# A change to a kernel

A Trainium2 kernel in raw Bass. Each change is traced through the code before it is run; then its result is given, and at the end why.

## The inputs

From the reference program:

~~~python
D_MODEL = 1024
BATCH = 1
SEQ = 256
DEPTH = 1
D_MIX = 1024
HG_HEADS = 4
HG_KDIM = 128
HG_VDIM = 128
HG_WIDTH = HG_HEADS * HG_VDIM
HG_CHUNK = 64
SW_HEADS = 4
SW_HDIM = 64
SW_WIDTH = SW_HEADS * SW_HDIM
SW_PATTERNS = ((128, 1), (512, 4), (2048, 16))
SW_BLOCK = 128
RK_HEADS = 4
RK_HDIM = 64
RK_WIDTH = RK_HEADS * RK_HDIM
RK_DECAY_LORA = 64
RK_AAA_LORA = 64
RK_MV_LORA = 32
RK_GATE_LORA = 128
RK_GN_EPS = 64e-5
HG_IN = 4 * HG_WIDTH
SW_IN = 3 * SW_WIDTH
RK_IN = 3 * RK_WIDTH + RK_DECAY_LORA + RK_AAA_LORA + RK_GATE_LORA
N_IN = HG_IN + SW_IN + RK_IN
D_FF = 2816
CONV_W = 3
PLE_DIM = 256
NORM_EPS = 1e-6
MEM_LEN = 256
EPS = 1e-6
NEG_INF = -1e30
CONV_WIDTH = 512
CONV_KERNEL = 31
NSA_HEADS = 8
HEAD_DIM = 64
NSA_WIDTH = NSA_HEADS * HEAD_DIM
NSA_KV_GROUPS = 2
HEADS_PER_GROUP = NSA_HEADS // NSA_KV_GROUPS
KV_WIDTH = NSA_KV_GROUPS * HEAD_DIM
MIX_WIDTH = CONV_WIDTH + NSA_WIDTH
ROT_DIM = HEAD_DIM // 4
ROPE_THETA = 500000.0
CMP_BLOCK = 32
CMP_STRIDE = 16
def setup_inputs(seed=0):
    out = dict(first_inputs(seed))
    for name, value in second_inputs(seed + 1).items():
        if name != "x":
            out[name + "_2"] = value
    return out
def setup_inputs(seed=0):
    import zlib
    import numpy as np
    out = dict(_drawn_inputs(seed))
    spreads = {}
    factors = {'norm_mix_g': 3.71,
     'norm_ffn_g': 4.109,
     'norm_ple_g': 8.0,
     'final_norm_g': 2.787,
     'hgrn_gnorm_g': 7.196,
     'rwkv_w2': 8.0,
     'rwkv_a0': 4.623,
     'rwkv_a2': 5.119,
     'rwkv_k_k': 6.656,
     'rwkv_k_a': 4.307,
     'rwkv_ln_w': 8.0,
     'rwkv_ln_b': 8.0,
     'ffn_conv_b': 4.439,
     'mix_norm_g_2': 5.917,
     'conv_dw_b_2': 3.35,
     'conv_ln_g_2': 6.249,
     'conv_ln_b_2': 7.512,
     'cmp_pos_2': 8.0,
     'cmp_b1_2': 8.0,
     'cmp_b2_2': 8.0,
     'mem_q_norm_g_2': 8.0,
     'mem_kv_norm_g_2': 8.0,
     'peer_norm_g_2': 8.0,
     'peer_w_q_2': 4.173,
     'peer_sub_keys_2': 4.145,
     'peer_u_2': 4.582,
     'peer_v_2': 4.157,
     'final_norm_g_2': 2.823}
    for name, (base, spread) in spreads.items():
        noise = np.random.default_rng([zlib.crc32(name.encode()), seed]).standard_normal(out[name].shape)
        drawn = base * np.exp(spread * noise) if base else spread * noise
        out[name] = jnp.asarray(drawn.astype(out[name].dtype))
    for name, factor in factors.items():
        out[name] = (out[name] * factor).astype(out[name].dtype)
    return out
~~~

## The kernel

This version passes the check below. Parts that the changes do not touch are left out, as marked.

~~~python
import concourse.bass as bass
import numpy as np
from concourse import mybir
from contextlib import ExitStack
F32 = mybir.dt.float32
F32R = mybir.dt.float32r
BF16 = mybir.dt.bfloat16
I32 = mybir.dt.int32
U32 = mybir.dt.uint32
ALU = mybir.AluOpType
ACT = mybir.ActivationFunctionType
AX = mybir.AxisListType
P = 128
T = 256
TT = T // P
D = 1024
KD = D // P
CW = 512
UNIT = 1024
UNITS = 4
# ... lines 21 to 30 left out
CONV_K, CONV_T = 31, 4
# ... lines 32 to 42 left out
EARLY_SELECT, EARLY_GATES = 36, 32
EARLY = EARLY_SELECT + EARLY_GATES
# ... lines 45 to 63 left out
for _name, _count in (("w_in feature", 5), ("w_in token", 3), ("mem_k", 2), ("mem_v", 2), ("w_out", 2), ("ffn_up", 11), ("ple_proj, ffn_down", 6),
                      ("ple_gate", 2), ("w_in_2 token", 3), ("w_in_2 feature", 2), ("w_out_2", 2), ("mem_q", 2), ("mem_o", 2), ("peer_q", 4), ("peer early u", EARLY // 4),
                      ("peer early v", EARLY // 4), ("peer", (P - EARLY) // 2 + 1)):
# ... lines 67 to 86 left out
    first = []
# ... lines 88 to 113 left out
class Lane:
    def __init__(self, sem, chained):
        self.sem, self.chained, self.n, self.steps, self.known = sem, chained, 0, [], {}
        self.strand, self.last = "main", {"main": 0}
    def now(self):
        return (self.sem, self.last[self.strand])
    def wait(self, *needs):
        for need in needs:
# ... lines 122 to 124 left out
            if self.known.get(id(sem), 0) < value:
                self.known[id(sem)] = value
                self.steps.append(lambda e, sem=sem, value=value: e.wait_ge(sem, value))
    def do(self, f, *needs, own=None):
# ... lines 129 to 132 left out
        self.last[self.strand] = self.n
        self.steps.append(lambda e: f(e).then_inc(self.sem, 1))
        return self.now()
    def quiet(self, f, *needs):
        self.wait(*needs)
        self.steps.append(f)
    def emit(self, e):
        for step in self.steps:
# ... lines 141 to 147 left out
    def take(self, n=1):
        lo, count = self.range[self.strand]
        turn = self.turn[self.strand]
        if n == 2 and turn % 2:
            turn += 1
        at = lo + turn % count
        assert not self.closed & set(range(at, at + n))
        self.turn[self.strand] = turn + n
        needs = [x for b in range(at, at + n) for x in self.free[b]]
        return at, self.pairs[at // 2][:, at % 2 * 512:(at % 2 + n) * 512], needs
    def release(self, at, n, *tokens):
        for b in range(at, at + n):
            self.free[b] = tokens
def build(nc, stream, cols, rows, consts0, consts1, consts2, x, mem, positions, small_w, cmp_w1, cmp_w2, peer_keys, p_t, out):
    ctx = ExitStack()
    with ctx:
        def sb(name, shape, dt=F32):
            return ctx.enter_context(nc.sbuf_tensor(name, shape, dt))
        def sem(name):
            return ctx.enter_context(nc.semaphore(name))
# ... lines 168 to 174 stand in the diff
        col = sb("col", [P, N_COLS])
        row = sb("row", [P, D])
        ident_iota = sb("ident_iota", [P, 2 * P])
        picks = sb("picks", [P, 3, T])
        ss = sb("ss", [P, 40])
        ident, iota = ident_iota[:, 0:P], ident_iota[:, P:2 * P]
        ps_chunk = [ctx.enter_context(nc.psum_tensor(f"ps_chunk{i}", [P, 1024], F32)) for i in range(2)]
        ps_misc = ctx.enter_context(nc.psum_tensor("ps_misc", [P, 4, 512], F32))
        misc = ps_misc[:, :, :].rearrange("p b n -> p (b n)")
        banks = Banks([ps_chunk[0][:, :], ps_chunk[1][:, :], misc[:, 0:1024], misc[:, 1024:2048]])
        s_w = [sem(f"s_w{i}") for i in range(UNITS)]
        s_hi1, s_hi = sem("s_hi1"), sem("s_hi")
        s_lo1, s_lo = sem("s_lo1"), sem("s_lo")
        s_use1, s_use = sem("s_use1"), sem("s_use")
        s_ev = sem("s_ev")
        s_out = sem("s_out")
        pe = Lane(sem("s_pe"), False)
        dve = Lane(sem("s_dve"), True)
        act = Lane(sem("s_act"), True)
        pool = Lane(sem("s_pool"), True)
# ... lines 195 to 198 left out
        def r(plan, name):
            at, n = plan[name]
            return row[:, at:at + n]
# ... lines 202 to 222 left out
        def fence():
            totals = [lane.now() for lane in work] + [(s_use, UNITS * chunk_at[0]), (s_ev, chunk_at[0])]
# ... lines 225 to 227 left out
        def mm(out, lhsT, rhs, start=True, stop=True):
            return lambda e: e.matmul(out, lhsT, rhs, start=start, stop=stop, skip_group_check=True)
# ... lines 230 to 289 left out
        def feed(e):
            def put(q, u):
                src = stream[u, :, :] if isinstance(u, int) else stream[bass.ds(u, 1), :, :].rearrange("a p n -> p (a n)")
                e.dma_start(raw[q][:, :], src).then_inc(s_w[q], 16)
            for q in range(UNITS):
                put(q, q)
            with e.Fori(1, chunk_at[0]) as i:
                for q in range(UNITS):
                    e.wait_ge(s_lo1, i * UNITS + (q + 1 - UNITS))
                    e.wait_ge(s_lo, i * UNITS + (q + 1 - UNITS))
                    put(q, i * UNITS + q)
        sp.steps.append(feed)
        def over_chunks(lane, first, count, body):
            def run(e):
                n, end = first, first + count
                while n < end and (n == first or n % 2):
                    body(e, n % 2, n, n // 2)
                    n += 1
                pairs = (end - n) // 2
                if pairs > 1:
                    with e.Fori(0, pairs) as i:
                        for slot in range(2):
                            body(e, slot, i * 2 + (n + slot), i + n // 2)
                    n += 2 * pairs
                while n < end:
                    body(e, n % 2, n, n // 2)
                    n += 1
            lane.steps.append(run)
        widths = {STREAM["w_in token"][0] + 2: RK_H * RK_N, STREAM["w_in_2 token"][0] + 1: 280}
        def split_hi(e, q, n, width=CW):
            e.wait_ge(s_w[q], n * 16 + 16)
            for part, used_up, made in ((0, s_use1, s_hi1), (1, s_use, s_hi)):
                if not isinstance(n, int) or UNITS * n + q >= 2:
                    e.wait_ge(used_up, n * UNITS + (q - 1))
                s = slice(part * CW, part * CW + width)
                e.activation(w_hi[q % 2][:, s], raw[q][:, s], ACT.Copy).then_inc(made, 1)
        def split_lo(e, q, n, parts=(0, 1), width=CW):
            for part, high, made in [((0, s_hi1, s_lo1), (1, s_hi, s_lo))[i] for i in parts]:
                e.wait_ge(high, n * UNITS + (q + 1))
                s = slice(part * CW, part * CW + width)
                e.tensor_tensor(w_lo[q % 2][:, s], raw[q][:, s], w_hi[q % 2][:, s].bitcast(F32),
                                ALU.subtract).then_inc(made, 1)
        halves_of_unit = ((0, s_lo1, s_use1), (1, s_lo, s_use))
        split_ahead = [1]
        def split_chunks(first, count, act_hooks=(), dve_hooks=(), more=0, ahead=2, act_lead={}, dve_lead={}):
            begin = split_ahead[0]
            split_ahead[0] = ahead
            for lane, split, hooks, lead in ((act, split_hi, act_hooks, act_lead), (dve, split_lo, dve_hooks, dve_lead)):
# ... lines 338 to 355 left out
                def run(e, body=body, split=split, hooks=hooks):
                    body(e, first, 0, False, begin)
                    n, end = first + 1, first + count + min(more, 1)
                    pairs = (end - n) // 2
                    if pairs > 2:
                        for _ in range(2):
                            body(e, n, (n - 1) % 2, True)
                            n += 1
                        with e.Fori(0, pairs - 1) as i:
                            for s in range(2):
                                body(e, i * 2 + (n + s), (n + s - 1) % 2, True)
                        n += 2 * (pairs - 1)
                    while n < end:
                        body(e, n, (n - 1) % 2, True)
                        n += 1
                    if more:
                        with e.Fori(0, more - 1) as i:
                            body(e, i + n, 0, False)
                    else:
                        for hook in hooks:
                            if hook:
                                hook(e, (n - 1) % 2, n - 1)
                        for q in range(1, ahead):
                            split(e, q, n)
# ... lines 380 to 382 left out
        def product3(e, o, stationary, moving, start, stop, low_x=None):
            for i, (a, b) in enumerate(((0, 0), (1, 0), (0, 1)) if low_x is None else ((0, 0), (0, 1), (1, 0))):
                if i == 2 and low_x is not None:
                    e.wait_ge(*low_x)
                last = e.matmul(o, stationary[a], moving[b], start=start and i == 0, stop=stop and i == 2,
                                skip_group_check=True)
            return last
        def high_x(e, o, w, k, start):
            for i, a in enumerate(w):
                e.matmul(o, a[:, k * P:(k + 1) * P], x_hi[:, k, :], start=start and i == 0, stop=False,
                         skip_group_check=True)
        def low_x(e, o, w, tiles, made):
            for k in tiles:
                e.wait_ge(*made[k][1])
                last = e.matmul(o, w[0][:, k * P:(k + 1) * P], x_lo[:, k, :], start=False, stop=k == KD - 1,
                                skip_group_check=True)
# ... lines 399 to 403 left out
        def multiply(name, token_major, by_k=(), between=None):
# ... lines 405 to 407 left out
            def first_two(e, slot, n):
# ... lines 409 to 415 left out
                for o, w in units:
                    for part, _, used_up in halves_of_unit:
                        low_x(e, o, w, range(4 * part, 4 * part + 4), by_k).then_inc(used_up, 1)
            def last_unit(e, slot, n):
                q = UNITS - 1
                w = (w_hi[q % 2], w_lo[q % 2])
                for t in range(TT):
                    for part, made, used_up in halves_of_unit:
# ... lines 424 to 429 left out
                        if t == TT - 1:
                            last.then_inc(used_up, 1)
# ... lines 432 to 435 left out
            def body(e, slot, n, half):
                room(e, n)
                fresh = isinstance(n, int) and n == first and by_k
                for q in range(UNITS):
# ... lines 440 to 447 left out
                    for part, made, used_up in halves_of_unit:
# ... lines 449 to 463 left out
                        last.then_inc(used_up, 1)
# ... lines 465 to 477 left out
        def woven_products(u, n, q, part, some, token_major, ps, left, x_made=None, tile_end=False):
            width = widths.get(n, CW)
            w = (w_hi[u % 2], w_lo[u % 2])
            _, made, used_up = halves_of_unit[part]
            def run(e):
                e.wait_ge(made, u + 1)
                if token_major:
                    if q == 0 and part == 0 and n:
                        e.wait_ge(*left[some])
                    k = 2 * q + part
                    if x_made:
                        e.wait_ge(*x_made[k][0])
                    last = product3(e, ps[:, some * CW:some * CW + width],
                                    [x[:, k, some * P:(some + 1) * P] for x in (x_hi, x_lo)],
                                    [a[:, part * CW:part * CW + width] for a in w], k == 0, k == KD - 1,
                                    x_made[k][1] if x_made else None)
                else:
                    if q % 2 == 0 and part == 0 and some == 0 and n:
                        e.wait_ge(*left[q // 2])
                    for k in range(4 * part + 2 * some, 4 * part + 2 * some + 2):
                        last = product3(e, ps[:, q * T:(q + 1) * T],
                                        [a[:, k * P:(k + 1) * P] for a in w],
                                        [x[:, k, :] for x in (x_hi, x_lo)], k == 0, k == KD - 1)
                if some:
                    last.then_inc(used_up, 1)
                elif tile_end:
                    last.then_inc(s_tile, 1)
            pe.quiet(run)
        def woven_first_two(u, ps, left, by_k, i):
            units = [(ps[:, q * T:(q + 1) * T], (w_hi[q], w_lo[q])) for q in range(2)]
            def high(e):
# ... lines 509 to 516 left out
            def low(e):
# ... lines 518 to 521 left out
        def woven_first_halves(u, ps, left, by_k, i):
            units = [(ps[:, q * T:(q + 1) * T], (w_hi[q], w_lo[q])) for q in range(2)]
            def high(which, tiles):
                def run(e):
                    if which[0] == 0 and tiles[0] == 0 and u:
                        e.wait_ge(*left)
                    for k in tiles:
                        e.wait_ge(*by_k[k][0])
                        for q in which:
                            o, w = units[q]
                            if k % 4 == 0:
                                e.wait_ge(halves_of_unit[k // 4][1], u + q + 1)
                            high_x(e, o, w, k, k == 0 and q == 0)
                return run
            def low(q, part):
                def run(e):
                    o, w = units[q]
                    low_x(e, o, w, range(4 * part, 4 * part + 4), by_k).then_inc(halves_of_unit[part][2], 1)
# ... lines 540 to 542 left out
        def dense(first, count, token_major, evac, *needs, by_k=(), pairs=1, func=lambda n: ACT.Copy, midway=None,
# ... lines 544 to 550 left out
            def evacuate(u):
                n, q = divmod(u, UNITS)
                width = widths.get(n, CW)
                for b in ((0, 1) if token_major and q == UNITS - 1 else (q // 2,) if not token_major and q % 2 else ()):
                    s = slice(b * CW, b * CW + width)
                    left = (s_eva, s_ev)[b]
                    def run(e, s=s, left=left, **scaled):
                        e.wait_ge(s_use, u + 1)
                        e.activation(evac(n)[:, s], ps_chunk[n % pairs][:, s], func(n), **scaled).then_inc(left, 1)
                    def by_token(e, s=s, left=left):
                        e.wait_ge(s_use, u + 1)
                        e.tensor_tensor(evac(n)[:, s].rearrange("p (k t) -> p k t", t=T),
                                        ps_chunk[n % pairs][:, s].rearrange("p (k t) -> p k t", t=T),
                                        scale[0].unsqueeze(1).broadcast_to([P, CW // T, T]),
                                        ALU.mult).then_inc(s_scaled if func(n) != ACT.Copy else left, 1)
# ... lines 566 to 612 left out
        def dense_again(first, end):
            split_up_to[0], dense_end[0] = UNITS * first + split_ahead[0], UNITS * end + 1
            split_ahead[0] = 1
            pool.wait((s_lo1, split_up_to[0]))
# ... lines 617 to 628 left out
        def copy_hook(first, dst):
            def hook(e, slot, m):
                e.wait_ge(s_use, m * UNITS + UNITS)
                at = m - first
                e.activation(dst(at) if isinstance(at, int) else dst(bass.ds(at, 1)), ps_chunk[slot][:, :],
                             ACT.Copy).then_inc(s_ev, 1)
# ... lines 635 to 743 left out
        def into_x(src, k, gain, needs):
            pieces = [src[:, i * T:(i + 1) * T] for i in range(src.shape[1] // T)]
            high = [act.do(lambda e, i=i, piece=piece: e.activation(x_hi[:, k + i, :], piece, ACT.Copy, scale=gain(k + i)),
# ... lines 747 to 811 left out
        def add_projection(name, by_k=()):
# ... lines 813 to 816 left out
            def add(e, slot, m):
                if m == first:
                    e.wait_ge(s_use, m * UNITS + UNITS)
                    e.tensor_tensor(h[:, :, 0:CW], h[:, :, 0:CW],
                                    ps_chunk[slot][:, :].rearrange("p (t n) -> p t n", t=TT), ALU.add).then_inc(s_ev, 1)
# ... lines 822 to 824 left out
                for t in range(TT):
                    e.wait_ge(*((s_tile, tile), (s_use, m * UNITS + UNITS))[t])
# ... lines 827 to 829 left out
                e.sem_inc(s_ev, 1)
# ... lines 831 to 839 left out
        def woven_projection(name, order, x_parts, needs, gain=None, turn_at=(0, 0)):
# ... lines 841 to 846 left out
            def first_half(e):
                e.wait_ge(s_use, first * UNITS + end_0)
                e.tensor_tensor(h[:, :, 0:CW], h[:, :, 0:CW],
                                ps_chunk[first % 2][:, :].rearrange("p (t n) -> p t n", t=TT), ALU.add).then_inc(s_ev, 1)
# ... lines 851 to 855 left out
            def second_half(e):
# ... lines 857 to 859 left out
                for t in range(TT):
                    e.wait_ge(*((s_tile, tile), (s_use, first * UNITS + 2 * UNITS))[t])
# ... lines 862 to 866 left out
                e.sem_inc(s_ev, 1)
            for i, (chunk, q) in enumerate(order):
# ... lines 869 to 871 left out
                for part, some in ((0, 0), (1, 0), (0, 1), (1, 1)) if last else ((0, 0), (0, 1), (1, 0), (1, 1)):
                    if chunk == 0:
# ... lines 874 to 876 left out
                        pe.wait(*x_parts[q, some])
# ... lines 878 to 923 left out
        def split_second():
            if split_ahead[0] == 1:
                dve.wait((s_lo1, UNITS * chunk_at[0] + 1))
# ... lines 927 to 929 left out
        def second_unit():
            assert split_ahead[0] == 1
            n, split_ahead[0] = chunk_at[0], 2
            def second_low():
                dve.wait((s_lo1, UNITS * n + 1))
# ... lines 935 to 979 left out
        def second_high(e):
            e.wait_ge(s_w[1], 16)
            e.wait_ge(s_hi1, 1)
            e.wait_ge(s_hi, 1)
            for part, made in ((0, s_hi1), (1, s_hi)):
                s = slice(part * CW, (part + 1) * CW)
                e.tensor_copy(w_hi[1][:, s], raw[1][:, s]).then_inc(made, 1)
# ... lines 987 to 1150 left out
        def rwkv():
# ... lines 1152 to 1277 left out
            halves = [slice(0, 4), slice(4, 8)]
# ... lines 1279 to 1420 left out
        def dense_chunks():
            later = {8: lambda: load("k1", lora, small_w), 12: lambda: load("k1", k1, consts1),
# ... lines 1423 to 1465 left out
        dve.wait((s_lo1, dense_end[0]))
# ... lines 1467 to 1469 left out
        def ffn(added):
# ... lines 1471 to 1478 left out
            def newest_tap(e, slot, m):
                i = m - first
                e.wait_ge(s_use, m * UNITS + UNITS)
# ... lines 1482 to 1489 left out
            def older_taps(e, slot, m):
# ... lines 1491 to 1503 left out
                e.sem_inc(s_ev, 1)
# ... lines 1505 to 1510 left out
            def gated(e, slot, m):
                i = m - first
                e.wait_ge(s_silu, i + 1)
                if not isinstance(i, int) or i > 1:
                    e.wait_ge(s_gl, i - 1)
                gv = GV[:, slot, :].rearrange("p (a t) -> p a t", a=2)
                e.tensor_tensor(gv, UC[:, slot, 0:2, :], UC[:, slot, 2:4, :], ALU.mult).then_inc(s_gv, 1)
                e.wait_ge(s_gv, i + 1)
                e.tensor_copy(GT_hi[:, bass.ds(i * 2, 2), :], gv).then_inc(s_gt, 1)
            def low_parts(e):
                def one(i, slot):
                    e.wait_ge(s_gt, i + 1)
                    e.tensor_tensor(GT_lo[:, bass.ds(i * 2, 2), :], GV[:, slot, :].rearrange("p (a t) -> p a t", a=2),
                                    GT_hi[:, bass.ds(i * 2, 2), :].bitcast(F32), ALU.subtract).then_inc(s_gl, 1)
# ... lines 1525 to 1542 left out
        def ffn_down(GT_hi, GT_lo, s_gl, first, count, into_p):
            pe.wait(into_p, *[x for b in range(4, 8) for x in banks.free[b]])
            places["ple"] = cut(2 * D)
            def rows_of(e, u, x, k, out, begin, end):
                for half, made, used_up in halves_of_unit:
# ... lines 1548 to 1551 left out
                    last.then_inc(used_up, 1)
# ... lines 1553 to 1564 left out
            act.wait((s_use, UNITS * first + 2))
# ... lines 1566 to 1572 left out
            dve.wait((s_use1, UNITS * (first + count)))
            sums = [[half_sum(t, 0) for t in range(TT)]]
            dve.wait((s_use, UNITS * (first + count)))
            sums.append([half_sum(t, 1) for t in range(TT)])
            dve.quiet(lambda e: e.sem_inc(s_ev, count), sums[1][-1])
# ... lines 1578 to 1581 left out
        def ple_and_norm(added):
# ... lines 1583 to 1615 left out
            halves = [slice(0, CW), slice(CW, D)]
            def hook(e, slot, m):
                at = m - first
                if at == 0:
                    e.wait_ge(s_use, m * UNITS + UNITS)
# ... lines 1621 to 1625 left out
                    e.sem_inc(s_ev, 1)
            def gated_sum(t):
                def run(e):
                    cols = halves[0]
                    e.wait_ge(s_gate_0, t + 1)
                    e.tensor_tensor(gate[:, t, cols], gate[:, t, cols], ple[:, t, cols], ALU.mult).then_inc(s_ple, 1)
                    e.wait_ge(s_ple, t + 1)
                    e.tensor_tensor(h[:, t, cols], h[:, t, cols], gate[:, t, cols], ALU.add).then_inc(s_ple_sum[t], 1)
                return run
            def first_gains(e, slot, m):
                if m == first:
                    cols = halves[0]
                    for t in range(TT):
                        e.wait_ge(s_ple_sum[t], 1)
                        e.tensor_tensor(xn[:, t, cols], h[:, t, cols], row[:, cols], ALU.mult).then_inc(s_gain, 1)
# ... lines 1641 to 1674 left out
            act.quiet(lambda e: e.sem_inc(s_ev, 1), gate_made[1])
# ... lines 1676 to 1778 left out
        def conv_module(Z2, first, x_parts):
# ... lines 1780 to 1789 left out
            made, summed = [], [None] * CONV_T
            def taps_by_pe():
                used_up = [None, None]
# ... lines 1793 to 1889 left out
        def nsa(Z2, first, causal, seen, seen_add, inv, pos_raw, cmpw1, cmpw2, begin, x_parts):
# ... lines 1891 to 1933 left out
            def queries():
# ... lines 1935 to 1939 left out
                two_pi, high = 2 * np.pi, 6.28125
# ... lines 1941 to 2104 left out
        def memory(added, *ends):
# ... lines 2106 to 2166 left out
            dve.wait((s_lo1, dense_end[0]))
            ends = [lane.now() for lane in work]
            return added_by["mem_o"], *ends
        def peer_select(added, *ends):
# ... lines 2171 to 2180 left out
            AU, BASE = cut(2, T), cut(2, T)
            PK = cut(3, T)
# ... lines 2183 to 2252 left out
            low, lower = BASE[:, 1, :], AU[:, 0, :]
# ... lines 2254 to 2279 left out
            rest = PK[:, 2, :]
# ... lines 2281 to 2297 left out
        s_gel, s_own, s_hih, s_hid = (sem(n) for n in ("s_gel", "s_own", "s_hih", "s_hid"))
        gel = [row[:, s * T:(s + 1) * T] for s in range(4)]
        u_early = UNITS * STREAM["peer early u"][0]
        chunk_early = STREAM["peer early u"][0]
        def u_products(e, b, w, u, tiles, part):
            _, made, used_up = halves_of_unit[part]
            e.wait_ge(made, u + 1)
            for k in tiles:
                last = product3(e, ps_chunk[b][:, 0:T], [a[w][:, k * P:(k + 1) * P] for a in (w_hi, w_lo)],
                                [x[:, k, :] for x in (x_hi, x_lo)], k == 0, k == KD - 1)
            if k % 4 == 3:
                last.then_inc(used_up, 1)
        def bank_left(e, i):
            if not isinstance(i, int) or i > 1:
                e.wait_ge(s_gel, i - 1)
        def early_gelu(e, q, i):
            e.wait_ge(s_use, i + (u_early + 1))
            if not isinstance(i, int) or i > 1:
                e.wait_ge(s_spill[q % 2], (i - q) * 8 + (q // 2) * 16)
            e.activation(gel[q % 2], ps_chunk[q % 2][:, 0:T], ACT.Gelu_apprx_tanh).then_inc(s_gel, 1)
            e.wait_ge(s_gel, i + 1)
            dst = early[i, :, :] if isinstance(i, int) else early[bass.ds(i, 1), :, :].rearrange("a p n -> p (a n)")
            e.dma_start(dst, gel[q % 2]).then_inc(s_spill[q % 2], 16)
# ... lines 2321 to 2323 left out
        def fetch(e, q, c=0):
            i = c * 4 + q
            src = early[i, :, :] if isinstance(i, int) else early[bass.ds(i, 1), :, :].rearrange("a p n -> p (a n)")
            e.dma_start(gel[(q + 2) % 4], src).then_inc(s_back[q % 4], 16)
        def early_rows():
# ... lines 2329 to 2348 left out
            def pool_rows(e):
# ... lines 2350 to 2354 left out
                for q in range(2):
                    split_lo(e, q, chunk_early + EARLY // 4)
            pe.steps.append(lambda e: tensor_rows(e, False))
            pool.wait((s_lo1, u_early + 1), (s_lo, u_early + 1))
            pool.steps.append(pool_rows)
            return activation_rows, tensor_rows
        def peer_gates():
            phase("peer", ("arena", [P, P * T], F32))
            G = places["arena"][:, :].rearrange("p (s n) -> p s n", n=4 * P)
            hot = [xn[:, 0, 512 * s:512 * s + 512].bitcast(BF16).rearrange("p (t q n) -> p t q n", t=4, n=P) for s in range(2)]
            gated_hot = [a.bitcast(BF16).rearrange("p (t q n) -> p t q n", t=4, n=P)
                         for a in (xn[:, 1, 0:768], picks[:, :, :].rearrange("p q n -> p (q n)"))]
            s_hot, s_gated, s_made, s_kept = (sem(n) for n in ("s_hot", "s_gated", "s_made", "s_kept"))
            groups = T // 4
            def loop(e, body):
                for g in range(4):
                    body(e, g, g)
                with e.Fori(1, groups // 4) as i:
                    for g in range(4):
                        body(e, i * 4 + g, g)
            def after(e, s, n, back):
                if not isinstance(n, int) or n >= back:
                    e.wait_ge(s, n - (back - 1))
            def hot_body(e, n, g):
# ... lines 2379 to 2381 left out
                def of_group(a, q):
                    return a.rearrange("p g t q -> p g (t q)")[:, n if isinstance(n, int) else bass.ds(n, 1), :].rearrange(
                        *(("p m -> p m",) if isinstance(n, int) else ("p g m -> p (g m)",))).bitcast(BF16).rearrange(
# ... lines 2385 to 2395 left out
            def made_body(e, n, g):
# ... lines 2397 to 2399 left out
                for i in range(4):
                    for piece in range(3):
                        last = e.matmul(ps_misc[:, g % 2, i * P:(i + 1) * P], hot[g % 2][:, i, 1, :],
                                        gated_hot[g % 2][:, i, piece, :], start=piece == 0, stop=piece == 2)
                last.then_inc(s_made, 1)
            def kept_body(e, n, g):
                e.wait_ge(s_made, n + 1)
                o = G[:, n, :] if isinstance(n, int) else G[:, bass.ds(n, 1), :].rearrange("p a n -> p (a n)")
                e.activation(o, ps_misc[:, g % 2, :], ACT.Copy).then_inc(s_kept, 1)
            def eight_rows(c, group, row):
                for q in range(2 * UNITS):
                    for g in (2 * q, 2 * q + 1):
                        group(c * 16 + g, g % 4)
                    for part in range(2):
                        row(c, q, part)
            def tensor_gates(e):
                def row(c, q, part):
                    i = c * 8 + (EARLY_SELECT + q)
                    if part == 0:
                        bank_left(e, i)
                    u_products(e, q % 2, q % 2, c * 8 + (u_early + EARLY_SELECT + q), range(4 * part, 4 * part + 4), part)
                group = lambda n, g: made_body(e, n, g)
                eight_rows(0, group, row)
                with e.Fori(1, EARLY_GATES // 8) as c:
                    eight_rows(c, group, row)
            def activation_gates(e):
                def row(c, q, part):
                    if part == 0:
                        ahead(e, q % 4, c * 2 + (EARLY_SELECT // 4 + q // 4), None)
                    else:
                        early_gelu(e, q, c * 8 + (EARLY_SELECT + q))
# ... lines 2431 to 2433 left out
                eight_rows(0, group, row)
                with e.Fori(1, EARLY_GATES // 8) as c:
                    eight_rows(c, group, row)
            dve.steps.append(lambda e: loop(e, hot_body))
            pe.steps.append(tensor_gates)
            act.steps.append(activation_gates)
            for lane in work:
                lane.wait((s_kept, groups))
        def peer_experts():
            v_chunk = STREAM["peer early v"][0]
            v0 = UNITS * v_chunk
            first, count = STREAM["peer"]
            chunk_at[0] = first + count
            u0 = UNITS * first
            rest = P - EARLY
            G = places["arena"][:, :].rearrange("p (t i) -> p t i", i=P)
            own = [xn[:, 1, s * T:(s + 1) * T] for s in range(2)]
            s_tile_0 = sem("s_tile_0")
            def v_unit(e, b, w, i, u, begin=False):
                e.wait_ge(s_hid, i + 1)
                for half, made, used_up in halves_of_unit:
                    e.wait_ge(made, u + 1)
                    for t in range(TT):
                        last = product3(e, ps_misc[:, 2 * t + half, :],
# ... lines 2458 to 2477 stand in the diff
                            last.then_inc(s_tile_0, 1)
                    last.then_inc(used_up, 1)
            def gate_row(e, b, slot, i, row_of_i=None):
                at = i if row_of_i is None else row_of_i
                g = G[:, :, at] if isinstance(at, int) else G[:, :, bass.ds(at, 1)].rearrange("p t a -> p (t a)")
                e.tensor_tensor(own[b], gel[slot], g, ALU.mult).then_inc(s_own, 1)
                e.wait_ge(s_own, i + 1)
                e.tensor_copy(hid_hi[:, b, :], own[b]).then_inc(s_hih, 1)
                e.wait_ge(s_hih, i + 1)
                e.tensor_tensor(hid_lo[:, b, :], own[b], hid_hi[:, b, :].bitcast(F32), ALU.subtract).then_inc(s_hid, 1)
            def tensor_early(e):
                def two(c, begin=False):
                    for q in range(2):
                        v_unit(e, q, q, c * 2 + q, c * 2 + (v0 + q), begin=begin and q == 0)
                two(0, True)
                with e.Fori(1, EARLY // 2) as c:
                    two(c)
            def activation_early(e):
                def four(c, end=False):
                    for q in range(UNITS):
                        begin = isinstance(c, int) and c == 0
                        if not (begin and q == 0):
                            split_hi(e, q, c + v_chunk)
                            if not (end and q):
                                e.wait_ge(s_own, c * 4 + q)
                                if begin and q < 3:
                                    e.wait_ge(s_spill[q - 1], EARLY // 2 * 16)
                                fetch(e, q + 1, c)
                four(0)
                with e.Fori(1, EARLY // 4 - 1) as c:
                    four(c)
                four(EARLY // 4 - 1, True)
            def vector_early(e):
                def four(c):
                    for q in range(UNITS):
                        begin = isinstance(c, int)
                        if not begin or q >= 2:
                            e.wait_ge(s_use, c * 4 + (v0 + q - 1))
                        if begin and q < 2:
                            e.wait_ge(s_gel, EARLY - 1 + q)
                            gate_row(e, q, q, q, EARLY - 2 + q)
                            continue
                        e.wait_ge(s_back[(q + 2) % 4], (c * 16 + 16) if q >= 2 else c * 16)
                        gate_row(e, q % 2, q, c * 4 + q, c * 4 + (q - 2))
                        if begin and q == 2:
                            e.wait_ge(s_lo1, v0 + 2)
                            e.wait_ge(s_lo, v0 + 2)
                        split_lo(e, q, c + v_chunk)
# ... lines 2526 to 2586 stand in the diff
            scratch = [[row[:, halves[t]] for t in range(TT)],
                       [xn[:, 1, halves[1]], picks[:, 0:2, :].rearrange("p q n -> p (q n)")]]
            for half in range(2):
                for t in range(TT):
                    squared[half, t] = act.do(lambda e, t=t, half=half: e.activation(
                        scratch[half][t], h[:, t, halves[half]], ACT.Square,
                        accum_out=ss[:, 2 * half + t:2 * half + t + 1]), added[half, t], own=False)
            first_sum = dve.do(lambda e: e.tensor_scalar(ss[:, BIAS:BIAS + TT], ss[:, 0:TT], 1.0 / D, EPS, ALU.mult, ALU.add),
                               squared[0, 0], squared[0, 1])
            gained = [dve.do(lambda e, t=t: e.tensor_tensor(hg[t][:, halves[0]], h[:, t, halves[0]], gain[:, halves[0]],
                                                            ALU.mult), own=False) for t in range(TT)]
            roots = [act.do(lambda e, t=t: e.activation(ss[:, ROOT + t:ROOT + t + 1], ss[:, 2 + t:3 + t], ACT.Sqrt,
                                                        scale=1.0 / D, bias=half_bias(t)), first_sum, squared[1, t], own=False)
                     for t in range(TT)]
            inverse = dve.do(lambda e: e.reciprocal(ss[:, INV:INV + TT], ss[:, ROOT:ROOT + TT]), *roots)
            act.wait(inverse, *gained)
            dve.wait(inverse)
            scaled = []
            for t in range(TT):
                done = act.do(lambda e, t=t: e.activation(hg[t][:, halves[0]], hg[t][:, halves[0]], ACT.Copy,
                                                          scale=ss[:, INV + t:INV + t + 1]), own=False)
                sp.wait(done)
                sp.steps.append(lambda e, t=t: e.dma_start(out[t * P:(t + 1) * P, halves[0]], hg[t][:, halves[0]]).then_inc(
                    s_out, 16))
                done = dve.do(lambda e, t=t: e.scalar_tensor_tensor(
                    out=hg[t][:, halves[1]], in0=h[:, t, halves[1]], scalar=ss[:, INV + t:INV + t + 1],
                    in1=gain[:, halves[1]], op0=ALU.mult, op1=ALU.mult), own=False)
                scaled.append(done)
                sp_out[0] += 32
            for t in range(TT):
                act.quiet(lambda e, t=t: e.dma_start(out[t * P:(t + 1) * P, halves[1]], hg[t][:, halves[1]]).then_inc(
# ... lines 2618 to 2646 left out
def feature_units(w):
    return w.reshape(KD, P, -1, P).transpose(2, 1, 0, 3).reshape(-1, P, UNIT)
# ... lines 2649 to 2655 left out
def lay_out(a):
# ... lines 2657 to 2677 left out
    for name, (first, count) in STREAM.items():
# ... lines 2679 to 2681 left out
    u = a["peer_u_2"][0].reshape(P, P, KD, P).transpose(0, 3, 2, 1).reshape(P, P, UNIT)
    v = a["peer_v_2"][0].reshape(P, P, D)
    peer = stream[UNITS * STREAM["peer early u"][0]:]
    peer[0:EARLY], peer[EARLY:2 * EARLY] = u[:EARLY], np.roll(v[:EARLY], 2, 0)
    rest = peer[2 * EARLY:]
    rest[0:2 * (P - EARLY):2] = u[EARLY:]
# ... lines 2688 to 2732 left out
~~~

## The check

Each version is built for the chip and then run in the instruction-level simulator with its race detector on. The run must end, and the outputs must be finite and agree with the reference within bounds. A version can fail by a data race, a semaphore race, a deadlock, NaN or inf, wrong values, a read of memory that it has not written, or a refusal by the build. The simulator fills memory that was never written with NaN and refuses most reads of bytes that still belong to an earlier tile.

## Change 1, to the kernel above

~~~diff
--- before.py
+++ after.py
@@ -168,7 +168,8 @@
         raw = [sb(f"raw{i}", [P, UNIT]) for i in range(UNITS)]
         w_hi = [sb(f"w_hi{i}", [P, UNIT], F32R) for i in range(2)]
         w_lo = [sb(f"w_lo{i}", [P, UNIT], F32R) for i in range(2)]
-        x_hi, x_lo = sb("x_hi", [P, KD, T], F32R), sb("x_lo", [P, KD, T], F32R)
+        x_both = sb("x_both", [P, 2, KD, T], F32R)
+        x_hi, x_lo = x_both[:, 0, :, :], x_both[:, 1, :, :]
         hid_hi, hid_lo = sb("hid_hi", [P, 2, T], F32R), sb("hid_lo", [P, 2, T], F32R)
         h = sb("h", [P, TT, D])
         xn = sb("xn", [P, TT, D])
@@ -2458,20 +2459,20 @@
                                         [x[:, b, t * P:(t + 1) * P] for x in (hid_hi, hid_lo)],
                                         [a[w][:, half * CW:(half + 1) * CW] for a in (w_hi, w_lo)], begin, False)
                     last.then_inc(used_up, 1)
-            def v_last(e, b, w, i, u):
+            def v_last(e, b, w, i):
                 tokens = [slice(t * P, (t + 1) * P) for t in range(TT)]
                 def times(t, half, x, weights, stop=False):
                     return e.matmul(ps_misc[:, 2 * t + half, :], x[:, b, tokens[t]],
                                     weights[w][:, half * CW:(half + 1) * CW], start=False, stop=stop, skip_group_check=True)
-                for half, high, low, used_up in ((0, s_hi1, s_lo1, s_use1), (1, s_hi, s_lo, s_use)):
+                for half, high, low, used_up in ((0, s_v_high1, s_lo1, s_v_done1), (1, s_v_high, s_lo, s_v_done)):
                     e.wait_ge(s_hih, i + 1)
-                    e.wait_ge(high, u + 1)
+                    e.wait_ge(high, rest)
                     for t in range(TT):
                         times(t, half, hid_hi, w_hi)
                     e.wait_ge(s_hid, i + 1)
                     for t in range(TT):
                         times(t, half, hid_lo, w_hi)
-                    e.wait_ge(low, u + 1)
+                    e.wait_ge(low, u0 + 2 * rest + 2)
                     for t in range(TT):
                         last = times(t, half, hid_hi, w_lo, True)
                         if half and t == 0:
@@ -2526,61 +2527,149 @@
                 four(0)
                 with e.Fori(1, EARLY // 4) as c:
                     four(c)
-            def unused(e, u):
-                e.wait_ge(s_lo, u + 1)
-                e.wait_ge(s_use, u)
-                e.sem_inc(s_use1, 1)
-                e.sem_inc(s_use, 1)
+            s_u_high1, s_u_high, s_v_high1, s_v_high = (sem(n) for n in ("s_u_high1", "s_u_high", "s_v_high1", "s_v_high"))
+            s_u_wide1, s_u_wide, s_u_done1, s_u_done = (sem(n) for n in ("s_u_wide1", "s_u_wide", "s_u_done1", "s_u_done"))
+            s_v_done1, s_v_done, s_cross, s_summed = (sem(n) for n in ("s_v_done1", "s_v_done", "s_cross", "s_summed"))
+            u_high, u_wide, u_done = (s_u_high1, s_u_high), (s_u_wide1, s_u_wide), (s_u_done1, s_u_done)
+            v_high, v_done, low_made = (s_v_high1, s_v_high), (s_v_done1, s_v_done), (s_lo1, s_lo)
+            cross = [xn[:, 1, 512 + s * T:512 + (s + 1) * T] for s in range(2)]
+            halves = [slice(half * CW, (half + 1) * CW) for half in range(2)]
+            def later(j, back):
+                return not isinstance(j, int) or j >= back
             def tensor_rest(e):
-                def u_row(b, j):
-                    bank_left(e, j + EARLY)
-                    for part in range(2):
-                        u_products(e, b, 0, j * 2 + u0, range(4 * part, 4 * part + 4), part)
+                def wide_products(b, j):
+                    if later(j, 2):
+                        e.wait_ge(s_summed, j - 1)
+                    else:
+                        e.wait_ge(s_gel, EARLY)
+                    for half in range(2):
+                        e.wait_ge(u_high[half], j + 1)
+                        for k in range(4 * half, 4 * half + 4):
+                            last = e.matmul(ps_chunk[b][:, 0:2 * T], w_hi[0][:, k * P:(k + 1) * P], x_both[:, :, k, :],
+                                            start=k == 0, stop=False, skip_group_check=True)
+                        last.then_inc(u_wide[half], 1)
+                def narrow_products(b, j):
+                    for half in range(2):
+                        e.wait_ge(low_made[half], j * 2 + (u0 + 1))
+                        for k in range(4 * half, 4 * half + 4):
+                            last = e.matmul(ps_chunk[b][:, 0:T], w_lo[0][:, k * P:(k + 1) * P], x_hi[:, k, :],
+                                            start=False, stop=k == KD - 1, skip_group_check=True)
+                        last.then_inc(u_done[half], 1)
                 def v_row(b, j):
-                    v_unit(e, b, 1, j + EARLY, j * 2 + (u0 + 3))
-                u_row(0, 0)
-                unused(e, u0 + 1)
-                u_row(1, 1)
-                v_row(0, 0)
+                    e.wait_ge(s_hid, j + (EARLY + 1))
+                    for half in range(2):
+                        e.wait_ge(low_made[half], j * 2 + (u0 + 4))
+                        for t in range(TT):
+                            last = product3(e, ps_misc[:, 2 * t + half, :],
+                                            [x[:, b, t * P:(t + 1) * P] for x in (hid_hi, hid_lo)],
+                                            [a[1][:, halves[half]] for a in (w_hi, w_lo)], False, False)
+                        last.then_inc(v_done[half], 1)
+                for j in range(2):
+                    wide_products(j, j)
+                    narrow_products(j, j)
                 with e.Fori(1, rest // 2) as m:
                     for b in range(2):
-                        u_row(b, m * 2 + b)
-                        v_row(1 - b, m * 2 + (b - 1))
-                unused(e, u0 + 2 * rest)
-                v_last(e, 1, 1, P - 1, u0 + 2 * rest + 1)
-            def gelu(e, b, j):
-                e.wait_ge(s_use, j * 2 + (u0 + 1))
-                e.wait_ge(s_own, j + (EARLY - 1))
-                e.activation(gel[b], ps_chunk[b][:, 0:T], ACT.Gelu_apprx_tanh).then_inc(s_gel, 1)
-            def gated(e, b, j):
-                e.wait_ge(s_gel, j + (EARLY + 1))
-                gate_row(e, b, b, j + EARLY)
-            def row_pairs(split, work_on_row):
-                def run(e):
-                    def pair(m):
-                        for b in range(2):
-                            split(e, 2 * b + 1, m + first)
-                            split(e, (2 * b + 2) % 4, m + (first + b))
-                            work_on_row(e, b, m * 2 + b)
-                    split(e, 0, first)
-                    pair(0)
-                    with e.Fori(1, rest // 2) as m:
-                        pair(m)
-                    split(e, 1, first + rest // 2)
-                return run
+                        wide_products(b, m * 2 + b)
+                        v_row(b, m * 2 + (b - 2))
+                        narrow_products(b, m * 2 + b)
+                v_row(0, rest - 2)
+                v_last(e, 1, 1, P - 1)
+            def activation_rest(e):
+                def u_highs(j, q, n):
+                    e.wait_ge(s_w[q], n * 16 + 16)
+                    for half in range(2):
+                        if later(j, 1):
+                            e.wait_ge(u_wide[half], j)
+                        else:
+                            e.wait_ge((s_use1, s_use)[half], u0 - 1)
+                        e.activation(w_hi[0][:, halves[half]], raw[q][:, halves[half]], ACT.Copy).then_inc(u_high[half], 1)
+                def v_highs(j, q, n):
+                    e.wait_ge(s_w[q], n * 16 + 16)
+                    for half in range(2):
+                        if later(j, 1):
+                            e.wait_ge(v_done[half], j)
+                        else:
+                            e.wait_ge((s_use1, s_use)[half], u0)
+                        e.activation(w_hi[1][:, halves[half]], raw[q][:, halves[half]], ACT.Copy).then_inc(v_high[half], 1)
+                def cross_out(b, j):
+                    e.wait_ge(s_u_wide, j + 1)
+                    if later(j, 2):
+                        e.wait_ge(s_summed, j - 1)
+                    e.activation(cross[b], ps_chunk[b][:, T:2 * T], ACT.Copy).then_inc(s_cross, 1)
+                def gelu(b, j):
+                    e.wait_ge(s_summed, j + 1)
+                    e.activation(gel[b], gel[b], ACT.Gelu_apprx_tanh).then_inc(s_gel, 1)
+                def row(b, j, q, n, nn):
+                    gelu(1 - b, j - 1)
+                    u_highs(j + 1, (q + 2) % 4, nn)
+                    cross_out(b, j)
+                    v_highs(j - 1, q + 1, n)
+                u_highs(0, 0, first)
+                u_highs(1, 2, first)
+                cross_out(0, 0)
+                row(1, 1, 2, first, first + 1)
+                with e.Fori(1, rest // 2 - 1) as m:
+                    row(0, m * 2, 0, m + first, m + first)
+                    row(1, m * 2 + 1, 2, m + first, m + (first + 1))
+                m = rest // 2 - 1
+                row(0, 2 * m, 0, first + m, first + m)
+                gelu(0, rest - 2)
+                cross_out(1, rest - 1)
+                v_highs(rest - 2, 3, first + m)
+                gelu(1, rest - 1)
+                v_highs(rest - 1, 1, first + m + 1)
+            def vector_rest(e):
+                def u_lows(j, q):
+                    for half in range(2):
+                        e.wait_ge(u_high[half], j + 1)
+                        if later(j, 1):
+                            e.wait_ge(u_done[half], j)
+                        e.tensor_tensor(w_lo[0][:, halves[half]], raw[q][:, halves[half]],
+                                        w_hi[0][:, halves[half]].bitcast(F32), ALU.subtract).then_inc(low_made[half], 1)
+                def v_lows(j, q):
+                    for half in range(2):
+                        e.wait_ge(v_high[half], j + 1)
+                        e.tensor_tensor(w_lo[1][:, halves[half]], raw[q][:, halves[half]],
+                                        w_hi[1][:, halves[half]].bitcast(F32), ALU.subtract).then_inc(low_made[half], 1)
+                def unused(q, n):
+                    e.wait_ge(s_w[q], n * 16 + 16)
+                    for half in range(2):
+                        e.sem_inc(low_made[half], 1)
+                def summed(b, j):
+                    e.wait_ge(s_u_done, j + 1)
+                    e.wait_ge(s_cross, j + 1)
+                    e.wait_ge(s_own, EARLY + j - 1 if isinstance(j, int) and j > 1 else EARLY if isinstance(j, int) else
+                              j + (EARLY - 1))
+                    e.tensor_tensor(gel[b], ps_chunk[b][:, 0:T], cross[b], ALU.add).then_inc(s_summed, 1)
+                def gated(b, j):
+                    e.wait_ge(s_gel, j + (EARLY + 1))
+                    gate_row(e, b, b, j + EARLY)
+                def row(b, j, q):
+                    summed(1 - b, j - 1)
+                    u_lows(j, q)
+                    gated(1 - b, j - 1)
+                    v_lows(j - 1, q + 1)
+                u_lows(0, 0)
+                unused(1, first)
+                row(1, 1, 2)
+                with e.Fori(1, rest // 2) as m:
+                    for b in range(2):
+                        row(b, m * 2 + b, 2 * b)
+                summed(1, rest - 1)
+                unused(0, first + rest // 2)
+                gated(1, rest - 1)
+                v_lows(rest - 1, 1)
             have_gain = load("gain_2", xn[:, 0, :], rows[3:4, :].broadcast_to([P, D]))
             pe.steps += [tensor_early, tensor_rest]
-            act.steps += [activation_early, row_pairs(split_hi, gelu)]
-            dve.steps += [vector_early, row_pairs(split_lo, gated)]
+            act.steps += [activation_early, activation_rest]
+            dve.steps += [vector_early, vector_rest]
             prepare_root()
             gain, hg = xn[:, 0, :], [raw[2 + t][:, :] for t in range(TT)]
-            halves = [slice(0, CW), slice(CW, D)]
             dve.wait(have_gain, *[(s_w[2 + t], 16 * (first + count)) for t in range(TT)])
             act.wait((s_own, P))
-            of_row = u0 + 2 * rest + 2
             added = {}
-            for half, t, done in ((0, 0, (s_use1, of_row)), (0, 1, (s_use1, of_row)), (1, 0, (s_tile_0, 1)),
-                                  (1, 1, (s_use, of_row))):
+            for half, t, done in ((0, 0, (s_v_done1, rest)), (0, 1, (s_v_done1, rest)), (1, 0, (s_tile_0, 1)),
+                                  (1, 1, (s_v_done, rest))):
                 added[half, t] = dve.do(lambda e, t=t, half=half: e.tensor_tensor(
                     h[:, t, halves[half]], h[:, t, halves[half]], ps_misc[:, 2 * t + half, :], ALU.add), done, own=False)
             squared = {}
~~~

### Trace

1. The hunks, in order:
 - `x_both` [P,2,KD,T] replaces the two tensors, and `x_hi` and `x_lo` become views of it.
 - `v_last` loses `u`. It waits on `s_v_high*` at `rest` and on low parts at `u0 + 2*rest + 2`, and increments `s_v_done*`.
 - Twelve semaphores are added, plus `cross` in `xn[:, 1, 512:1024]`.
 - `tensor_rest` now uses 512-column matmuls into `ps_chunk[b][:, 0:512]`, then low-weight matmuls into columns 0:256.
 - `activation_rest` makes high parts, copies the cross half out and runs gelu in place.
 - `vector_rest` makes low parts, sums the two halves, gates, and has an `unused`.
 - The tail waits on `s_v_done1`, `s_tile_0` and `s_v_done`.

2. Constants: `EARLY` = 68, `rest` = 60, `count` = 31. Stream unit u0+2j holds u row j, v row j is at u0+2j+3, and u0+1 and u0+120 are unused.

3. `x_both` takes the same bytes as the two tensors it replaces. The moving operand `x_both[:, :, k, :]` is 2 × 256 = 512 columns, partition taken from dim 0, with a later step of KD*T elements inside its own row. The output `ps_chunk[b][:, 0:2*T]` is 512 fp32, one 2 KiB bank, the limit for one matmul. The operand is legal.

4. The accumulation flags. `start=k == 0` clears the bank's bits, and the first matmul writes all 512 columns. The remaining seven accumulate, and the `w_lo` matmuls add into columns 0:256 with `start=False`. Columns 256:512 collect w_hi·x_lo, columns 0:256 collect w_hi·x_hi + w_lo·x_hi. Their sum in `summed` equals the old three products. The arithmetic closes.

5. Low counts on DVE. `u_lows(0,0)` brings `s_lo*` to u0+1, `unused(1, first)` to u0+2, `u_lows(1,2)` to u0+3, `v_lows(0,3)` to u0+4. For row j, `u_lows(j)` gives u0+2j+1 and `v_lows(j-1)` gives u0+2j+2. At j = 30 these are u0+61 and u0+62; at j = 59, u0+119 and u0+120. Then `unused` gives u0+121 and `v_lows(59,1)` gives u0+122. PE waits `j*2 + (u0 + 1)` and `j*2 + (u0 + 4)`, and `v_last` waits u0+122. All match, and the counts follow unit order, so `feed` reuses raw slots in the right sequence.

6. Is there a cycle in the first trips? PE wide(0) needs u_high 1. Activation makes `u_highs(0)`, then `u_highs(1)` once u_wide is 1. DVE makes `u_lows(0)`, PE narrow(0) gives u_done 1, `cross_out(0,0)` gives s_cross 1, and `summed(0,0)` gives 1. Then `gelu(0,0)`, s_gel 69, `gated(0,0)`, and `v_highs(0,3)` then feeds `v_lows(0,3)`. The s_w wait for unit u0+4 needs only s_lo at u0+1. At m = 1, wide(2) waits s_summed 1, v_row(0) waits s_hid 69 and low u0+4, and narrow(2) waits low u0+5. `summed(1,1)` needs u_done 2, s_cross 2 and s_own 68, all available. No cycle.

7. Final trip: `cross_out(1, 59)` precedes `v_highs(58, 3)`. DVE `v_lows(58,3)` waits v_high 59, then `summed(1,59)` needs u_done 60. PE narrow(59) needs low u0+119, already made, and comes before `v_row(0,58)`. `gelu(1,59)` follows s_summed 60. This also drains.

8. PSUM reuse: wide(j) waits `s_summed >= j - 1`, meaning `summed(j-2)` finished. That read both `ps_chunk[b]` and `cross`, and had waited for `s_cross`. The bank is free of its DVE and ScalarE readers before PE writes it. `cross_out` and `summed` of one row both use that bank, but `summed` waits for `s_cross`, so the reads are serial. `cross_out(j)` waits s_u_wide, but narrow(j) on PE waits only for `low_made`. Does anything hold narrow(j) until `cross_out(j)` has read the bank? For row 0, narrow(0) waits s_lo1 ≥ u0+1 and then writes `ps_chunk[0][:, 0:T]`. `cross_out(0,0)` reads `ps_chunk[0][:, T:2*T]` after s_u_wide ≥ 1. These share a bank and all quadrants. No wait in `narrow_products` names `s_cross`, and `u_lows(0)` has none either. The PE write and ScalarE read are unordered. The Trainium skill's PSUM page says such a pair raises PSUM_COLLISION even on disjoint columns. Suspicion confirmed.

9. `w_hi[0]` reuse. Who reads it? PE wide(j), and DVE in `u_lows(j)` through `w_hi[0][:, halves[half]].bitcast(F32)`. Who overwrites it? `u_highs(j+1)`, whose only reuse wait is `e.wait_ge(u_wide[half], j)` with its own argument, here satisfied when wide products of the previous row finish. For j = 0, `u_highs(1, 2, first)` waits s_w[2] and u_wide ≥ 1. The s_w[2] fill depended on an earlier low count near u0-1, not on `u_lows(0)`. Preceding Activation work, `u_highs(0)`, does not wait on it either.

10. Does a later wait cover it for a middle row? Before `u_highs(31)` stands `gelu(1 - b, 29)`, waiting s_summed 30. `summed(29)` comes before `u_lows(30)` on DVE, so it does not show that read complete. The s_w wait for unit u0+62 shows low count u0+59, while `u_lows(30)` makes u0+61. u_wide 31 is PE's part alone. ScalarE can therefore replace `w_hi[0]` with row 31 while DVE still subtracts row 30. The removed path used `split_hi`, whose `used_up` wait followed products that had consumed the low part; `u_wide` lost that implication. This is a write against an unordered read on every row but the last.

11. `w_hi[1]`: `v_highs(j)` waits v_done j, and v_row waited for the low part, so DVE's read is finished. `w_lo[0]`: `u_lows(j)` waits u_done j, covering PE's read. Both close.

12. `unused`: after `u_lows(0,0)` come `e.wait_ge(s_w[q], ...)` and `e.sem_inc(low_made[half], 1)`. The Trainium skill's PSUM page states that a sequencer instruction waits only for dispatch of earlier engine work. The increment can hence stand in for the tensor_tensor's own, letting narrow(0) pass at u0+1 early. The removed `unused` waited on s_lo and s_use first. This is a possible semaphore race as well, but depends on how the increment executes.

13. Ranking: the missing orders in steps 8 and 9 exist on every schedule and start with row 0. The clearest is ScalarE `u_highs(1)` writing `w_hi[0]` against DVE `u_lows(0)` reading it, joined by the PSUM bank conflict between narrow and `cross_out`. Step 12 ranks next, and wrong values would only follow from these. The forecast is a data race.

Verdict before the run: it fails with a data race (chance of passing: 5 in 100).

### Result

The version failed with a semaphore race.

~~~text
SemaphoreRace: DVE (I-9176) increments semaphore 106:s_lo1 from 329 to 330 and is not ordered after SP (I-96)'s wait for it >= 328, which can be met by DVE (I-9166) (incremented it to 328) and also by this update: on hardware the wait may pass after either.
~~~

## Trying a fix

Step 12's fault: with `u0` = 328, `unused(1, first)` takes `s_lo1` from 329 to 330, unordered behind I-9166's 328, which SP's wait counts. Both `unused` calls need the preceding count first. Steps 8 and 9 also hold: `narrow_products` needs `s_cross`; `u_highs` needs the previous low part.

~~~diff
--- before.py
+++ after.py
@@ -2550,4 +2550,5 @@
                         last.then_inc(u_wide[half], 1)
                 def narrow_products(b, j):
+                    e.wait_ge(s_cross, j + 1)
                     for half in range(2):
                         e.wait_ge(low_made[half], j * 2 + (u0 + 1))
@@ -2581,4 +2582,5 @@
                         if later(j, 1):
                             e.wait_ge(u_wide[half], j)
+                            e.wait_ge(low_made[half], j * 2 + (u0 - 1))
                         else:
                             e.wait_ge((s_use1, s_use)[half], u0 - 1)
@@ -2635,4 +2637,5 @@
                     e.wait_ge(s_w[q], n * 16 + 16)
                     for half in range(2):
+                        e.wait_ge(low_made[half], n * UNITS + q)
                         e.sem_inc(low_made[half], 1)
                 def summed(b, j):
~~~

The `unused` waits are for 329 and 448, both reached by earlier DVE work, so each increment follows those that SP's wait counted. `u_highs(j+1)` now follows `u_lows(j)`, and `narrow_products(j)` follows `cross_out(j)`. Neither added wait depends on later work of its own engine, so no cycle appears. The remaining risk is another hidden ordering fault, or the simulator's treatment of the unstopped cross half; a pass is likely. Chance of passing: 82 in 100.

The patched version passed the check.

The run confirms that the reported semaphore race is gone and that the added waits cause no deadlock; the patched version was not run on a chip. The patch cures the fault. The waits for steps 8 and 9 were not tested alone, so the run does not prove either. The `s_cross` wait gives up the overlap of the `w_lo` matmuls with the copy out of the same bank; the 512-column matmuls stay.

## Why change 1 failed

The deciding rule for a wait for at least a count: an increment that it did not count but that could stand in for one it counted is safe only if ordered after the wait or after the increments it counted. A sequencer instruction waits for dispatch of earlier engine work, not completion (the Trainium skill's PSUM page), and the `s_w[1]` wait in front of it shows only that `feed` had passed its waits for 326, so `sem_inc` had neither order.

A chip is exposed too: with `s_lo` really at 328, an early increment shows 329, and PE's `narrow_products(0, 0)` may read `w_lo[0]` while `u_lows` still writes it. How often that happens was not run.

Before the change no `sem_inc` touched the low counts in this part: every unit had a `split_lo`, and PE's `unused` incremented the use counts only after `s_use` had reached `u`.

The trace in hindsight. Step 12 found the cause but closed it as possible only, "depends on how the increment executes", although the rule it cited answers that. Step 13 then ranked it below steps 8 and 9, on the ground that those "exist on every schedule and start with row 0", and so forecast a data race. That ground does not separate them: `unused` follows `u_lows(0, 0)` on DVE behind only an `s_w[1]` wait, so its missing order also exists on every schedule and starts at row 0. Step 5 checked only totals ("All match"), not which instruction could supply each value; asking that of `feed`'s waits would have named SP as well as PE. Its conclusion that `feed` "reuses raw slots in the right sequence" therefore did not follow.

Steps 8 and 9 hold on the code, though the failing run did not report either. The patched version orders both: `narrow_products` waits for `s_cross`, and `u_highs` for the low count that `u_lows` of the previous row makes.

To carry over. When a change puts a bare `sem_inc` on a semaphore that the same engine's compute instructions also increment, check, for each wait that does not count it but that it could help to meet, that it is ordered after that wait or after the increments which the wait counts; a wait for their last value in front of it, as in the patch, gives the second order. Matching totals show neither. A fault that a cited rule already settles should not be ranked as merely possible.
